# A change to a kernel

A Trainium2 kernel in raw Bass. Each change is traced through the code before it is run; then its result is given, and at the end why.

## The inputs

From the reference program:

~~~python
D_MODEL = 1024
BATCH = 1
SEQ = 1024
DEPTH = 2
DEC_BATCH = 8
DEC_SEQ = 4
PAST_LEN = 8192
PAGE_SIZE = 128
MIX_W = D_MODEL
N_MIXERS = 4
BRANCH_W = MIX_W // N_MIXERS
S5_CH = 16
S5_GROUPS = BRANCH_W // S5_CH
S5_STATE = 64
HGRN_HEADS = 4
HGRN_DK = 64
HGRN_DV = BRANCH_W // HGRN_HEADS
MLSTM_HEADS = 4
MLSTM_DH = BRANCH_W // MLSTM_HEADS
RET_HEADS = 4
RET_DK = 32
RET_DV = BRANCH_W // RET_HEADS
ROPE_BASE = 10000.0
CHUNK = 64
EPS = 1e-6
LOGI_PAD = -1e30
PROJ_SIZES = (
    BRANCH_W, BRANCH_W,
    HGRN_HEADS * HGRN_DK, HGRN_HEADS * HGRN_DK, BRANCH_W, BRANCH_W,
    BRANCH_W, BRANCH_W, BRANCH_W, BRANCH_W, MLSTM_HEADS, MLSTM_HEADS, BRANCH_W,
    RET_HEADS * RET_DK, RET_HEADS * RET_DK, BRANCH_W, BRANCH_W,
)
D_IN = sum(PROJ_SIZES)
kernel_name = 'hymba_style_s5_hgrn2_mlstm_retnet_step'
~~~

The reference program's inputs, by name, type and shape:

~~~text
x_prompt: float32 [1, 1024, 1024]
x_sample: float32 [8, 4, 1024]
state_s5_re: float32 [2, 8, 16, 64]
state_s5_im: float32 [2, 8, 16, 64]
state_hgrn: float32 [2, 8, 4, 64, 64]
state_mlstm_C: float32 [2, 8, 4, 64, 64]
state_mlstm_n: float32 [2, 8, 4, 64]
state_mlstm_m: float32 [2, 8, 4]
state_ret: float32 [2, 8, 4, 32, 64]
norm_w: float32 [2, 1024]
w_in: float32 [2, 1024, 3592]
w_out: float32 [2, 1024, 1024]
final_norm_w: float32 [1024]
s5_lambda_re: float32 [2, 16, 64]
s5_lambda_im: float32 [2, 16, 64]
s5_B_re: float32 [2, 16, 64, 16]
s5_B_im: float32 [2, 16, 64, 16]
s5_C_re: float32 [2, 16, 16, 64]
s5_C_im: float32 [2, 16, 16, 64]
s5_D: float32 [2, 256]
s5_log_dt: float32 [2, 16]
s5_w_glu: float32 [2, 256, 256]
hgrn_lb_logits: float32 [2, 256]
mlstm_b_i: float32 [2, 4]
mlstm_b_f: float32 [2, 4]
~~~

## The kernel

This version passes the check below. Parts that the changes do not touch are left out, as marked.

~~~python
from contextlib import ExitStack
import numpy as np
import concourse.bass as bass
from concourse import mybir
F32 = mybir.dt.float32
F32R = mybir.dt.float32r
U8 = mybir.dt.uint8
ALU = mybir.AluOpType
ACT = mybir.ActivationFunctionType
AX = mybir.AxisListType.X
P = 128
D = 1024
KT = D // P
SEQ, DEPTH, NB, DSEQ = 1024, 2, 8, 4
PAST = 8192
HALF = SEQ // 2
TS = NB * DSEQ
W = HALF + TS
WP = HALF + P
CH = 128
NCH = HALF // CH
WC = 264
D_IN = 3592
EPS = 1e-6
BLOCKS = [
# ... lines 26 to 33 left out
BLOCK = {b[0]: b for b in BLOCKS}
class Signal:
    def __init__(self, nc, ctx, name, keys, unit=1):
        self.sem = ctx.enter_context(nc.semaphore(name))
        self.name, self.unit, self.fired, self.keys = name, unit, set(), list(keys)
        self.value = {k: unit * (i + 1) for i, k in enumerate(self.keys)}
    def inc(self, key):
        assert key in self.value and key not in self.fired, (self.name, key)
        self.fired.add(key)
        return self.sem, self.unit
    def at(self, key):
        return self.sem, self.value[key]
class Chain:
    def __init__(self, nc, ctx, name):
        self.sem, self.n = ctx.enter_context(nc.semaphore(name)), 0
    def inc(self):
        self.n += 1
        return self.sem, 1
    def now(self):
        return self.sem, self.n
class Bank:
    def __init__(self, nc, ctx, name, uses, tensor):
        self.t = tensor
        self.full = Signal(nc, ctx, name + "_full", uses)
        self.free = Signal(nc, ctx, name + "_free", uses)
    def claim(self, pe, key):
        i = self.full.keys.index(key)
        if i:
            pe.wait_ge(*self.free.at(self.full.keys[i - 1]))
def pieces_of_block(n, name):
    odd = n % 2
    kinds = ([(j, m) for j in range(2) for m in range(1 + odd)] if BLOCK[name][3] == "ch"
             else [(t,) for t in range(NCH + odd)])
    return [(n, name) + k for k in kinds]
def weave(a, b):
    def groups(steps):
        out = []
        for x in steps:
            if out and (x[1] in ("A0", "A1", "P", "N", "u", "store") or x[1] is None or isinstance(x[1], tuple) and x[1][0] == "take"):
                out[-1].append(x)
            else:
                out.append([x])
        return out
# ... lines 77 to 88 left out
    def project(n, br, after=None):
        out, late = [], []
        for b in BLOCKS:
            if b[0][:2] == br and br in parts:
                ks = pieces_of_block(n, b[0])
                for k in ks:
                    out += [(("proj", n, b[0]), ("mm", k))] + late
                    late = [(("proj", n, b[0]), ("take", k))]
                late += (after or {}).get(b[0], [])
        return out + late
# ... lines 99 to 121 left out
    def norm(n):
        return [(("norm", n), t) for t in range(NCH + n % 2)]
    def outs(n):
        return [(("out", n), (n, b, t)) for b in range(4) for t in range(NCH + n % 2)]
    def s5set(l):
        return [(("s5set", l), x) for x in ("c", "v", "w", "s")] if "s5" in parts else []
    def s5(n, stages):
        return [(("s5", n), x) for x in stages] if "s5" in parts else []
# ... lines 130 to 150 left out
LEVELS = [64, 32, 16, 8, 4, 2, 1]
NL = len(LEVELS)
SLEV = [2, 1]
DLEV = [16, 8, 4, 2, 1]
DB = 32
CONST = {}
# ... lines 157 to 177 left out
    at, cols = 0, []
    for k, a in parts.items():
        a = np.asarray(a, np.float32)
        full = np.zeros((P, a.shape[1]), np.float32)
# ... lines 182 to 203 left out
def trunk_kernel(nc, inp, out, parts=("hg", "ml", "rt", "s5")):
    plan = make_plan(parts)
    ctx = ExitStack()
    with ctx:
        def sb(name, shape, dt=F32):
            return ctx.enter_context(nc.sbuf_tensor(name, shape, dt))
        def signal(name, keys, unit=1):
            return Signal(nc, ctx, name, keys, unit)
        def tiles_of(n):
            return range(NCH + n % 2)
        def chunk_len(c):
            return CH if c < NCH else TS
        def cols(c):
            return slice(c * CH, c * CH + chunk_len(c))
        def outs_of(n):
            return [(n, b, t) for b in range(4) for t in tiles_of(n)]
# ... lines 220 to 228 left out
        for s, part in plan:
# ... lines 230 to 246 left out
        def decayed_q(c):
            return ex.rearrange("p (a x) -> p a x", a=2) if c < NCH else hq2[:, :, 2 * HALF:2 * W]
        def mix_rows(br, n):
            if br == "hg" and n % 2:
                return [8, 9]
            return {"s5": [0, 1], "hg": [2, 3], "ml": [4, 5], "rt": [6, 7]}[br]
        def mix_order(n):
            return [k for br in ("s5", "hg", "ml", "rt") for k in mix_rows(br, n)]
        score_keys, upd_keys, aux_keys = [], [], []
        for s, part in plan:
# ... lines 257 to 285 left out
        psum = ctx.enter_context(nc.psum_tensor("psum", [P, 8, 512], F32))
        PB = [Bank(nc, ctx, f"proj{i}", [k for k in proj_uses if bank_of[k] == i], psum[:, i, :]) for i in range(3)]
        scores = Bank(nc, ctx, "scores", score_keys, psum[:, 3:5, :])
        outb = Bank(nc, ctx, "outb", mixes, psum[:, 5, :])
        aux = Bank(nc, ctx, "aux", aux_keys, psum[:, 6, :])
        upd = Bank(nc, ctx, "upd", upd_keys, psum[:, 7, :])
        const = sb("const", [P, inp["c_packed"].shape[1]])
        cm = sb("cm", [P, inp["c_masks"].shape[1]], U8)
        def C(name):
            at, rows, width = CONST[name]
            return const[0:rows, at:at + width]
        ident = C("ident")
# ... lines 298 to 311 left out
        ST = sb("ST", [P, 4, CH])
# ... lines 313 to 322 left out
        QE = sb("QE", [P, NL, 2, CH])
# ... lines 324 to 331 left out
            def __init__(self, name, size):
                self.t, self.at, self.size, self.name = sb(name, [P, size]), 0, size, name
            def take(self, *shape, rows=P):
                n = int(np.prod(shape))
                v = self.t[0:rows, self.at:self.at + n]
                self.at += n
                assert self.at <= self.size, (self.name, self.at)
                if len(shape) > 1:
                    names = "abcd"[:len(shape)]
                    v = v.rearrange(f"p ({' '.join(names)}) -> p {' '.join(names)}", **dict(zip(names[1:], shape[1:])))
                return v
        R1, R2 = Carve("r1", 8480), Carve("r2", 10200)
        cm_wide = R1.take(inp["c_masks"].shape[1])
        R1.at = 0
        hq, hk, hcum = R1.take(2 * W), R1.take(2 * W), R1.take(2 * W)
        hv, hgate = R1.take(5, 256), R1.take(5, 256)
        at = R1.at
        E = R1.take(10, 2 * CH)
        R1.at = at
        hf, hu = R1.take(2 * W), R1.take(2 * W)
        R1.at = 0
        rq, rk = R1.take(4, W), R1.take(W)
        rv, rgate = R1.take(5, 256), R1.take(5, 256)
        at = R1.at
        rtab, rtmp = R1.take(4, W), R1.take(2, HALF)
        R1.at = at
# ... lines 358 to 362 left out
        G_, SP_, M_, WK_, A_ = range(5)
        R2.at = 0
# ... lines 365 to 367 left out
        at = R2.at
        ct = [R2.take(8 * 9 * 16) for _ in range(2)]
        R2.at = at
        cWT = R2.take(8, 2, P)
        cK = cW.rearrange("p r q s c -> p (r q s c)")[0:16, :].rearrange("p (g x) -> p g x", g=16)
        R2.at = 0
        ux, U = R2.take(2, W), R2.take(16, 72)
        sG = R2.take(2, 8, 64)
        at = R2.at
        sX, sE = R2.take(2, 8, 65), R2.take(2, 8, 64)
        R2.at = at
        yT = R2.take(2, W)
        R2.at = at + 8 * 65 * 2 + 1024
        sMx = R2.take(16 * P)
        sWT, sT = sMx.rearrange("p (q r x) -> p q r x", q=8, r=2), sMx.rearrange("p (g x) -> p g x", g=16)
        at = R2.at
        sV = R2.take(2, 8, P)
        R2.at = at
        stmp = [R2.take(8, 64) for _ in range(2)]
        R2.at = at
        yg = R2.take(2, W)
        R2.at = at + 2048
        wglu = R2.take(2, 256)
        sX0 = R2.take(2, 8, NB)
        sXf = R2.take(2, 8, NB)
        Yall = sG.rearrange("p r q b -> p (r q b)")
        Ys = sb("Ys", [64, 16, NB])
        gt = U.rearrange("p g b -> p (g b)")[:, 0:2 * W].rearrange("p (j w) -> p j w", j=2)
        s5c = sb("s5c", [P, DEPTH, 3, 8])
        s5v = sb("s5v", [P, 26, 16])
        s5i = sb("s5i", [P, 16], mybir.dt.int32)
        s5x = sb("s5x", [P, 2, 8])
        s5d = sb("s5d", [P, DEPTH, 2])
        s5p = sb("s5p", [P, 2, 16, 9])
        Tm = nc.dram_tensor("Tm", (DEPTH, 16, P, P), F32, kind="Internal").ap()
        WTm = nc.dram_tensor("WTm", (DEPTH, P, 16 * P), F32, kind="Internal").ap()
        VTm = nc.dram_tensor("VTm", (DEPTH, P, 2, 8, P), F32, kind="Internal").ap()
        Em = nc.dram_tensor("Em", (DEPTH, P, 1024), F32, kind="Internal").ap()
        ud = nc.dram_tensor("ud", (256, W), F32, kind="Internal").ap()
        yd = nc.dram_tensor("yd", (256, W), F32, kind="Internal").ap()
        gate_of = {"hg": hgate, "rt": rgate, "ml": mgate}
        x1 = nc.dram_tensor("x1", (SEQ + TS, D), F32, kind="Internal").ap()
        x2 = nc.dram_tensor("x2", (SEQ + TS, D), F32, kind="Internal").ap()
        def x_rows(x, n, t):
            return x[n % 2 * HALF + t * P:n % 2 * HALF + (t + 1) * P, :] if t < NCH else x[SEQ:SEQ + TS, :]
        def x_src(n, t):
            if n >= 2:
                return x_rows(x1, n, t)
            return x_rows(inp["x_prompt"][0], n, t) if t < NCH else inp["x_sample"].rearrange("b s d -> (b s) d")
# ... lines 417 to 443 left out
        hg_mixes = [m for m in mixes if m[0] == "hg"]
# ... lines 445 to 471 left out
        s5n = [s for s in steps if s[0] == "s5"]
# ... lines 473 to 477 left out
        set_dve = signal("set_dve", [s + (i,) for s in s5sets for i in ("E", "V", "W")])
        set_out = signal("set_out", [s + (i,) for s in s5sets for i in range(11)], 16)
        set_zero = signal("set_zero", [(t, l) for t in range(1, 8) for l in range(DEPTH)], 16)
        s5_in = {i: signal(f"s5_in_{i}", s5n, 16) for i in ("E", "W", "G", "T", "V", "Y")}
        s5_u = signal("s5_u", [s + (i,) for s in s5n for i in range(8 + 4 * (s[1] % 2))], 16)
        s5_us = signal("s5_us", s5n, 16)
        s5_xi = signal("s5_xi", [s + (i, b) for s in s5n if s[1] % 2 for i in range(2) for b in range(NB)], 16)
        s5_y = signal("s5_y", [s + (i,) for s in s5n for i in range(8 + 4 * (s[1] % 2))], 16)
        s5_clear = signal("s5_clear", s5n)
        s5_rot = signal("s5_rot", s5n)
        s5_lin = signal("s5_lin", s5n)
        s5_act = signal("s5_act", [s + (i,) for s in s5n for i in ("sq", "tanh")])
        s5_dve = signal("s5_dve", [s + (i,) for s in s5n for i in ("skip", "cube", "gelu", "mixed")])
        s5_out = signal("s5_out", [s + (i, b) for s in s5n if s[1] % 2 for i in range(2) for b in ["p", *range(NB)]], 16)
        def piece_psum(key):
            if BLOCK[key[1]][3] == "ch":
                c0, width = (0, HALF) if key[0] % 2 == 0 else ((0, HALF // 2), (HALF // 2, W - HALF // 2))[key[3]]
                return PB[bank_of[key]].t[:, 0:width], c0, width
            lo, hi = (0, P) if key[2] < NCH else (P - TS, P)
            return PB[bank_of[key]].t[lo:hi, 0:BLOCK[key[1]][2]], key[2], hi - lo
        def before(keys, key, back=1):
            i = keys.index(key)
            return keys[i - back] if i >= back else None
        def split_after(s, part):
            if s[0] == "norm":
                return part == 1 and s[1] == 0
            i = None
            if s[0] == "proj" and part == ("mm", pieces_of_block(*s[1:])[0]):
                i = w_loads.index(s[1:]) + 1
            if s[0] == "out" and part[1:] == (3, 1):
                i = w_loads.index((s[1], "wo", 3)) + 1
            return i is not None and i < len(w_loads) and w_loads[i][1] != "wo"
        def levels(c):
            return LEVELS if c < NCH else SLEV
        def halves(ap, w):
            return ap.rearrange("p (m g w) -> p m g w", g=2, w=w)
        def chunk(buf, c):
            return buf[:, c * 2 * CH:c * 2 * CH + 2 * chunk_len(c)]
        def by_chunk(buf, j, at, ln, rows=slice(0, P)):
            hi = min(at + ln, HALF)
            main = buf[rows, 0:2 * HALF].rearrange("p (c j t) -> p c j t", j=2, t=CH)[:, at // CH:hi // CH, j]
            out = [(main, lambda v: v[:, 0:hi - at].rearrange("p (c t) -> p c t", t=CH))]
            if at + ln > HALF:
                out.append((buf[rows, 2 * HALF + j * TS:2 * HALF + (j + 1) * TS], lambda v: v[:, HALF - at:ln]))
            return out
# ... lines 523 to 525 left out
        def _(sp):
# ... lines 527 to 544 left out
            def load_until(i):
                while loads and len(w_loads) - len(loads) <= i:
                    load_weights()
# ... lines 548 to 560 left out
            def stored(n):
                for s in range(3):
                    ks = [k for k in out_pieces if k[0] <= n and oslot[k] == s]
                    sp.wait_ge(*xo_out[s].at(ks[-1]))
            def norm_weights(n):
                src = inp["final_norm_w"] if n == "final" else inp["norm_w"][n // 2]
                sp.dma_start(normw[:, :], src.rearrange("(o d) -> o d", o=1).broadcast_to([P, D])).then_inc(*nw_in.inc(n))
# ... lines 568 to 571 left out
            sp.dma_start(lb[:, 0:4].rearrange("p (l j) -> p l j", l=2),
                         inp["hgrn_lb_logits"].rearrange("l (j p) -> p l j", p=P)).then_inc(*const_in.inc(2))
            sp.dma_start(gb[:, 0:2], inp["mlstm_b_i"].rearrange("l h -> h l")).then_inc(*const_in.inc(3))
            sp.dma_start(gb[:, 2:4], inp["mlstm_b_f"].rearrange("l h -> h l")).then_inc(*const_in.inc(4))
            load_x((0, 1))
            load_until(1)
            if s5n:
                v3 = lambda i: s5v[:, i, :].rearrange("p (l q) -> p l q", l=DEPTH)
                for l in range(DEPTH):
                    sp.dma_start(v3(0)[:, l], inp["s5_lambda_re"][l].rearrange("(q a) p -> (a p) q", a=2)).then_inc(*vec_in.inc(4 * l))
                    sp.dma_start(v3(1)[:, l], inp["s5_lambda_im"][l].rearrange("(q a) p -> (a p) q", a=2)).then_inc(*vec_in.inc(4 * l + 1))
                    for a in range(2):
                        sp.dma_start(v3(2)[64 * a:64 * a + 64, l], inp["s5_log_dt"][l].rearrange("(o q a) -> a o q", a=2, o=1)[a].broadcast_to([64, 8])
                                     ).then_inc(*vec_in.inc(4 * l + 2 + a))
                sp.dma_start(s5d[:, :, :], inp["s5_D"].rearrange("l (j p) -> p l j", p=P)).then_inc(*vec_in.inc(8))
            def permuted(ap, t):
                a = ap.rearrange("(g c) w -> c g w", c=16)
                return a[:, :, t * 64:(t + 1) * 64] if t < 8 else a[:, :, HALF + (t - 8) * NB:HALF + (t - 7) * NB]
            for s, part in plan:
                if s[0] == "s5set" and part == "c":
                    l = s[1]
                    if l:
                        sp.wait_ge(*s5_dve.at(("s5", 0, "mixed")))
                    for ri, nm in enumerate(("re", "im")):
                        sp.dma_start(cB[:, ri], inp["s5_B_" + nm][l].rearrange("(q a) p c -> (a p) q c", a=2)).then_inc(*set_in.inc(s + (ri,)))
                        for d in range(2):
                            sp.dma_start(cCn[:, ri, :, 64 * d:64 * d + 64], inp["s5_C_" + nm][l].rearrange("(f g) c p -> (g c) f p", f=2)
                                         ).then_inc(*set_in.inc(s + (2 + 2 * ri + d,)))
                    for t in range(1, 8) if l == 0 else ():
                        z = mixT[0:16, :, :].rearrange("p k w -> p (k w)")[:, 0:16 * 16 * t].rearrange("p (g x) -> p g x", g=16)
# ... lines 602 to 616 left out
                elif s[0] == "s5" and part == "u":
# ... lines 618 to 635 left out
                    sp.wait_ge(*s5_us.at(s))
                    sp.wait_ge(*s5_clear.at(s))
                    for t in range(nt):
                        dst = U[16 * t:16 * t + 16, :, 0:64] if t < 8 else U[16 * (t - 4):16 * (t - 3), :, 64:72]
                        sp.dma_start(dst, permuted(ud, t)).then_inc(*s5_u.inc(s + (t,)))
                    if odd:
                        for ri, nm in enumerate(("re", "im")):
                            for b in range(NB):
                                v = inp["state_s5_" + nm][l, b].rearrange("(q a) p -> (a p) q", a=2)
                                sp.dma_start(sX0[:, ri, :, b], v).then_inc(*s5_xi.inc(s + (ri, b)))
                    sp.dma_start(wglu, inp["s5_w_glu"][l].rearrange("(k p) c -> p k c", p=P)).then_inc(*s5_in["G"].inc(s))
                elif s[0] == "s5" and part == "y":
                    n, l = s[1], s[1] // 2
                    sp.wait_ge(*scores.full.at(s + (0,)))
                    if n % 2:
                        sp.wait_ge(*upd.full.at(s + ("w",)))
# ... lines 652 to 654 left out
                elif s[0] == "s5" and part == "s":
# ... lines 656 to 663 left out
                        src = (Yall[16 * t:16 * t + 16, :].rearrange("p (g b) -> p g b", g=16) if t < 8
                               else Ys[16 * (t - 8):16 * (t - 7), :, :])
                        sp.dma_start(permuted(yd, t), src).then_inc(*s5_y.inc(s + (t,)))
                    sp.wait_ge(*s5_y.at(s + (nt - 1,)))
                    sp.dma_start(yT[:, :, 0:Wn], yd[:, 0:Wn].rearrange("(j p) w -> p j w", p=P)).then_inc(*s5_in["Y"].inc(s))
                    if odd:
                        for ri, nm in enumerate(("re", "im")):
                            sp.dma_start(out["p_s5_" + nm][l, 0].rearrange("(q a) p -> (a p) q", a=2), s5x[:, ri, :]).then_inc(*s5_out.inc(s + (ri, "p")))
                            for b in range(NB):
                                sp.dma_start(out["d_s5_" + nm][l, b].rearrange("(q a) p -> (a p) q", a=2), sXf[:, ri, :, b]).then_inc(*s5_out.inc(s + (ri, b)))
                elif s[0] == "norm":
                    n = s[1]
                    if part == 0:
                        if n >= 1:
                            sp.wait_ge(*rot_done.at(n - 1))
                        if n >= 2:
# ... lines 680 to 686 left out
                elif s[0] == "proj" and part == ("mm", pieces_of_block(*s[1:])[0]):
                    n = s[1]
                    load_until(w_loads.index(s[1:]) + 2)
                    if s[2] == "ml_ifg" and n % 2:
                        if n // 2:
                            sp.wait_ge(*pre_dve.at(("mlpre", n - 2, 0)))
                        sp.dma_start(m0[:, :], inp["state_mlstm_m"][n // 2].rearrange("b h -> h b")).then_inc(*m_in.inc(n // 2))
                    if s[2] == "rt_qk":
                        m = [m for m in hg_mixes if m[1] == n]
                        if m:
                            sp.wait_ge(*y_done.at(m[-1]))
                        else:
                            sp.wait_ge(*PB[bank_of[("norm", n, tiles_of(n)[-1], 1)]].full.at(("norm", n, tiles_of(n)[-1], 1)))
                        sp.dma_start(rtab, inp["c_rot"][n % 2].rearrange("p (k w) -> p k w", k=4)).then_inc(*tab_in.inc(n))
                elif s[0] == "mlpre" and part == "store" and s[1] % 2:
                    l = s[1] // 2
# ... lines 703 to 780 left out
        def _(pool):
# ... lines 782 to 786 left out
            def split_low():
                b = blocks.pop(0)
                prev = before(in_blocks, b, 2)
                if prev is not None:
                    pool.wait_ge(*PB[bank_of[last_piece[prev]]].full.at(last_piece[prev]))
                pool.wait_ge(*whi_done.at(b))
                width = BLOCK[b[1]][2]
                nc.gpsimd.tensor_tensor(wlo[:, hslot[b], :, 0:width], wraw[:, wslot[b], :, 0:width],
                                        whi[:, hslot[b], :, 0:width].bitcast(F32), ALU.subtract).then_inc(*wlo_done.inc(b))
            def power(k):
                s = tslot[k]
                pool.wait_ge(*ssq_done.at(k))
                nc.gpsimd.tensor_scalar(rstd[:, s:s + 1], ssq[:, s:s + 1], 1.0 / D, EPS, ALU.mult, ALU.add).then_inc(*pool_done.inc())
                pool.wait_ge(*pool_done.now())
                nc.gpsimd.tensor_tensor(rstd[:, s:s + 1], rstd[:, s:s + 1], epow[:, 0:1], ALU.pow).then_inc(*rstd_done.inc(k))
            for s, part in plan:
# ... lines 803 to 821 left out
                elif s in mixes and part == "N":
                    T = chunk_len(s[2])
# ... lines 824 to 831 left out
        def _(act):
# ... lines 833 to 835 left out
            def split_high():
                b = blocks.pop(0)
                prev = before(in_blocks, b, 2)
                if prev is not None:
                    act.wait_ge(*PB[bank_of[last_piece[prev]]].full.at(last_piece[prev]))
                act.wait_ge(*wr_in[wslot[b]].at(b))
                width = BLOCK[b[1]][2]
                nc.scalar.activation(whi[:, hslot[b], :, 0:width], wraw[:, wslot[b], :, 0:width], ACT.Copy).then_inc(*whi_done.inc(b))
            def square_sum(k):
                act.wait_ge(*xt_in[tslot[k]].at(k))
                prev = before(all_tiles, k, 2)
                if prev is not None:
                    act.wait_ge(*rstd_done.at(prev))
                r = P if k[1] != (NCH if k[0] != "final" else 2 * NCH) else TS
                if before(all_tiles, k):
                    act.wait_ge(*ssq_done.at(before(all_tiles, k)))
                nc.scalar.activation(th[0:r, :, :].rearrange("p a b -> p (a b)"), xt[0:r, tslot[k], :], ACT.Square,
                                     accum_out=ssq[0:r, tslot[k]:tslot[k] + 1]).then_inc(*ssq_done.inc(k))
# ... lines 854 to 857 left out
            def take_piece(k):
# ... lines 859 to 890 left out
                elif name == "ml_q":
                    act.wait_ge(*ml_clear.at(n))
                    for par in range(2):
                        r = slice(par * 64, par * 64 + 64)
                        nc.scalar.activation(mq[r, 2 * k[2] + par, at:at + ln], ps[r, :], ACT.Copy).then_inc(
                            *(done if par else act_done.inc()))
                elif name == "ml_k":
                    nc.scalar.activation(mk[:, k[2], at:at + ln], ps, ACT.Copy, scale=0.125).then_inc(*done)
                elif name == "ml_v":
                    nc.scalar.activation(mvv[0:ln, at, :, 0:64], ps.rearrange("p (h v) -> p h v", h=4), ACT.Copy).then_inc(*done)
                elif name == "ml_o":
                    nc.scalar.activation(mo[0:ln, at, :], ps, ACT.Tanh, scale=0.5).then_inc(*done)
                elif name == "s5_x":
                    hi = min(at + ln, HALF)
                    parts_ = [(at, hi, 8, 0)] + [(HALF, W, DSEQ, HALF)] * (at + ln > HALF)
                    for a, e, tau, base in parts_:
                        size = HALF if base == 0 else TS
                        dst = ux[:, k[2], base:base + size].rearrange("p (t b) -> p t b", t=tau)[:, :, (a - base) // tau:(e - base) // tau]
                        nc.scalar.activation(dst, ps[:, a - at:e - at].rearrange("p (b t) -> p t b", t=tau), ACT.Copy).then_inc(
                            *(done if a == parts_[-1][0] else act_done.inc()))
                elif name in ("hg_i", "rt_v"):
                    nc.scalar.activation((hv if name == "hg_i" else rv)[0:ln, at, :], ps, ACT.Copy).then_inc(*done)
            for s, part in plan:
                if s[0] == "norm":
# ... lines 915 to 924 left out
                    for g in range(2):
                        u = ("norm", n, t, g)
                        act.wait_ge(*PB[bank_of[u]].full.at(u))
                        nc.scalar.activation(hhi[:, 4 * g:4 * g + 4, t * P:t * P + r],
                                             PB[bank_of[u]].t.rearrange("p (k c) -> p k c", k=4)[:, :, 0:r],
                                             ACT.Copy).then_inc(*hhi_done.inc((n, t, g)))
                if split_after(s, part):
                    split_high()
                if s[0] == "proj" and part[0] == "take":
                    take_piece(part[1])
                elif s[0] == "s5set" and part == "c":
# ... lines 936 to 944 left out
                    for ri in range(2):
                        for f in range(2):
                            for a in range(2):
                                src = aux.t[64 * a:64 * a + 64, (2 * ri + f) * P:(2 * ri + f + 1) * P].rearrange("p (q a c) -> p q a c", q=4, a=2)[:, :, a, :]
                                fin = ri == f == a == 1
                                nc.scalar.activation(cCT[64 * a:64 * a + 64, ri, 4 * f:4 * f + 4, :], src, ACT.Copy).then_inc(
                                    *(aux.free.inc(s + ("C",)) if fin else act_done.inc()))
                elif s[0] == "s5set" and part == "w":
                    for ri in range(2):
                        act.wait_ge(*scores.full.at(s + (ri,)))
                        for b in range(2):
                            nc.scalar.activation(cWT[:, 4 * b:4 * b + 4, ri, :], scores.t[:, b, :].rearrange("p (q x) -> p q x", q=4), ACT.Copy).then_inc(
                                *(scores.free.inc(s + (ri,)) if b else act_done.inc()))
                    for r in range(2):
                        act.wait_ge(*scores.full.at(s + (2 + r,)))
                        for a in range(2):
                            dst = cK.rearrange("p (q a) x -> p q a x", a=2)[:, 4 * r:4 * r + 4, a, :]
                            nc.scalar.activation(dst, scores.t[0:16, a, :].rearrange("p (q x) -> p q x", q=4), ACT.Copy).then_inc(
                                *(scores.free.inc(s + (2 + r,)) if a else act_done.inc()))
                elif s[0] == "s5" and part == "y":
                    n = s[1]
                    odd = n % 2
                    k = s + (1,)
                    act.wait_ge(*scores.full.at(k))
                    if odd:
                        act.wait_ge(*aux.full.at(s + ("y",)))
                    Yv = Yall.rearrange("p (q a b) -> p q a b", q=8, a=2)
                    Ysv = Ys.rearrange("p (q a) b -> p q a b", a=2)
                    for a in range(2):
                        nc.scalar.activation(Yv[:, :, a, :], scores.t[:, a, :].rearrange("p (q b) -> p q b", q=8), ACT.Copy).then_inc(
                            *(scores.free.inc(k) if a else act_done.inc()))
                    if odd:
                        act.wait_ge(*upd.full.at(s + ("y",)))
                        nc.scalar.activation(Ysv[:, :, 0, :], upd.t[0:64, 0:8 * NB].rearrange("p (q b) -> p q b", q=8), ACT.Copy).then_inc(*upd.free.inc(s + ("y",)))
                        nc.scalar.activation(Ysv[:, :, 1, :], aux.t[0:64, 0:8 * NB].rearrange("p (q b) -> p q b", q=8), ACT.Copy).then_inc(*aux.free.inc(s + ("y",)))
                elif s[0] == "s5" and part == "g":
                    Wn = HALF + TS * (s[1] % 2)
                    act.wait_ge(*s5_dve.at(s + ("skip",)))
                    nc.scalar.activation(gt[:, :, 0:Wn], yT[:, :, 0:Wn], ACT.Square).then_inc(*s5_act.inc(s + ("sq",)))
                    act.wait_ge(*s5_dve.at(s + ("cube",)))
# ... lines 985 to 1037 left out
                elif s in mixes and part == "A0":
                    n, c = s[1:]
                    T = chunk_len(c)
# ... lines 1041 to 1069 left out
                elif s in mixes and part == "B0":
                    br, n, c = s
                    T = chunk_len(c)
# ... lines 1073 to 1104 left out
                elif s in mixes and part == "D":
                    br, n, c = s
                    T = chunk_len(c)
# ... lines 1108 to 1114 left out
        def _(dve):
            keep_phase = []
            def settle():
                dve.wait_ge(*dve_done.now())
# ... lines 1119 to 1134 left out
            def scale_rows(k):
                sl = tslot[k]
                r = P if k[1] != (NCH if k[0] != "final" else 2 * NCH) else TS
                dve.wait_ge(*rstd_done.at(k))
                nc.vector.scalar_tensor_tensor(xt[0:r, sl, :], xt[0:r, sl, :], rstd[0:r, sl:sl + 1], normw[0:r, :],
                                               ALU.mult, ALU.mult).then_inc(*h_done.inc(k))
# ... lines 1141 to 1186 left out
            for s, part in plan:
# ... lines 1188 to 1222 left out
                    def tt(o, a, b, op):
                        nc.vector.tensor_tensor(o, a, b, op).then_inc(*dve_done.inc())
# ... lines 1225 to 1240 left out
                    def ts(o, a, x, y, op0, op1=None):
                        (nc.vector.tensor_scalar(o, a, x, y, op0, op1) if op1 is not None else nc.vector.tensor_scalar(o, a, x, None, op0)).then_inc(*dve_done.inc())
                        settle()
# ... lines 1244 to 1262 left out
                        def less_turns(ph):
                            ts(T2, ph, 1 / (2 * np.pi), 12582912.0, ALU.mult, ALU.add)
                            ts(T2, T2, -12582912.0, None, ALU.add)
                            for piece in (6.28125, 2 * np.pi - 6.28125):
                                nc.vector.scalar_tensor_tensor(ph, T2, -piece, ph, ALU.mult, ALU.add).then_inc(*dve_done.inc())
                                settle()
# ... lines 1269 to 1373 left out
                elif s[0] == "s5" and part == "w":
                    n, l = s[1], s[1] // 2
                    odd = n % 2
                    def tt(o, a, b, op, inc=None):
                        nc.vector.tensor_tensor(o, a, b, op).then_inc(*(inc or dve_done.inc()))
                    if not odd:
                        if n:
                            dve.wait_ge(*s5_out.at(("s5", n - 1, 1, NB - 1)))
                        nc.vector.memset(s5x[:, :, :], 0.0).then_inc(*dve_done.inc())
                    wr, wi = (scores.t[:, i, :].rearrange("p (q b) -> p q b", q=8) for i in range(2))
                    Er, Ei = sE[:, 0], sE[:, 1]
                    t, u = stmp
                    dve.wait_ge(*s5_in["E"].at(s))
                    dve.wait_ge(*scores.full.at(s + (0,)))
# ... lines 1388 to 1398 left out
                    for i in range(2):
                        for q in range(8):
                            nc.vector.tensor_tensor_scan(sG[:, i, q, :], s5c[:, l, 2, q:q + 1].broadcast_to([P, 64]), sG[:, i, q, :],
                                                         s5x[:, i, q:q + 1], ALU.mult, ALU.add).then_inc(*dve_done.inc())
                    nc.vector.tensor_copy(sX[:, :, :, 0], s5x[:, :, :]).then_inc(*dve_done.inc())
                    settle()
                    tt(t, Er, sG[:, 0], ALU.mult)
# ... lines 1406 to 1410 left out
                    tt(u, Ei, sG[:, 0], ALU.mult)
                    settle()
                    tt(sX[:, 1, :, 1:65], t, u, ALU.subtract)
                    settle()
                    nc.vector.tensor_copy(s5x[:, :, :], sX[:, :, :, 64]).then_inc(*dve_done.inc())
                    if odd:
                        dve.wait_ge(*s5_xi.at(s + (1, NB - 1)))
                        dve.wait_ge(*upd.full.at(s + ("w",)))
                        A = [s5c[:, l, i, :].rearrange("p (q o) -> p q o", o=1).broadcast_to([P, 8, NB]) for i in range(2)]
                        t8, u8 = (x[:, :, 0:NB] for x in stmp)
                        ws = upd.t[:, 0:16 * NB].rearrange("p (r q b) -> p r q b", r=2, q=8)
                        for i, op in ((0, ALU.subtract), (1, ALU.add)):
                            settle()
                            tt(t8, A[0], sX0[:, i], ALU.mult)
                            tt(u8, A[1], sX0[:, 1 - i], ALU.mult)
                            settle()
                            tt(sXf[:, i], t8, u8, op)
                        settle()
                        tt(sXf, sXf, ws, ALU.add, upd.free.inc(s + ("w",)))
                        dve.wait_ge(*upd.free.at(s + ("w",)))
                    settle()
                    nc.vector.memset(small[0:1, 57:58], 0.0).then_inc(*s5_rot.inc(s))
                elif s[0] == "s5" and part == "g":
                    n, l = s[1], s[1] // 2
                    Wn = HALF + TS * (n % 2)
# ... lines 1436 to 1521 left out
                    def per_chunk(slot, lo, hi, w):
                        return rows[:, slot, lo:hi].rearrange("p (c w) -> p c w", w=w)
# ... lines 1524 to 1542 left out
                elif s in mixes and part == "A1":
# ... lines 1544 to 1549 left out
                    nc.vector.tensor_copy(hdec[:, c % 2, :, 0:nb], E[:, 8, 0:2 * T].rearrange("p (j t) -> p j t", j=2)[:, :, L - 1:T:L]).then_inc(*dve_done.inc())
                    for i, w in enumerate(levels(c)):
                        ks = [halves(v, w)[:, :, 0] for v in (E[:, i, 0:2 * T], chunk(hk, c))]
                        nc.vector.tensor_tensor(ks[0], ks[0], ks[1], ALU.mult).then_inc(*dve_done.inc())
                    nc.vector.tensor_tensor(E[:, 7, 0:2 * T], E[:, 7, 0:2 * T], chunk(hk, c), ALU.mult).then_inc(*dve_done.inc())
                    dve.wait_ge(*hg_pad.at(n))
                    q2 = hq2[:, :, c * 2 * CH:c * 2 * CH + 2 * T]
                    for i, w in enumerate(levels(c)):
                        e2 = E[:, i, 0:2 * T].rearrange("p (o m g w) -> p o m g w", o=1, g=2, w=w)[:, :, :, 1].broadcast_to([P, 2, T // w, w])
                        nc.vector.tensor_tensor(QE[:, i, :, 0:T].rearrange("p a (m w) -> p a m w", w=w), e2,
                                                q2.rearrange("p a (m g w) -> p a m g w", g=2, w=w)[:, :, :, 1], ALU.mult).then_inc(*dve_done.inc())
                    settle()
                    nc.vector.memset(small[0:1, 61:62], 0.0).then_inc(*hg_prod.inc(s))
                    if prev:
                        dve.wait_ge(*outb.full.at(prev))
                    nc.vector.tensor_tensor(decayed_q(c), E[:, 8, 0:2 * T].rearrange("p (o x) -> p o x", o=1).broadcast_to([P, 2, 2 * T]),
                                            q2, ALU.mult).then_inc(*hg_qd.inc(s))
                elif s in hg_mixes and part == "P":
                    c = s[2]
                    T = chunk_len(c)
# ... lines 1570 to 1573 left out
                    if c == NCH:
                        dve.wait_ge(*outb.full.at(before(mixes, s)))
                    dve.wait_ge(*scores.full.at(s + (0,)))
                    ls = DLEV if c < NCH else SLEV
# ... lines 1578 to 1593 left out
                elif s in mixes and part == "B0" and s[0] != "hg":
                    br, n, c = s
                    T = chunk_len(c)
                    prev = before(mixes, s)
                    stt = ST if c < NCH else STs
                    if prev:
                        dve.wait_ge(*outb.full.at(prev))
                    if br == "rt":
                        dve.wait_ge(*scores.full.at(s + (0,)))
# ... lines 1603 to 1617 left out
                elif s in mixes and part == "N":
# ... lines 1619 to 1662 left out
                    if nb == 1:
# ... lines 1664 to 1668 left out
                        else:
                            S = S_hg if br == "hg" else S_ml
# ... lines 1671 to 1724 left out
        def _(pe):
            pe.wait_ge(*const_in.at(4))
            pe.wait_ge(*pool_setup.at("all"))
            for s, part in plan:
# ... lines 1729 to 1774 left out
                elif s[0] == "s5set" and part == "w":
                    pe.wait_ge(*set_dve.at(s + ("W",)))
                    for ri in range(2):
                        scores.claim(pe, s + (ri,))
                        for q in range(8):
                            mm = nc.tensor.transpose(scores.t[:, q // 4, q % 4 * P:(q % 4 + 1) * P], cW[:, ri, q].rearrange("p s c -> p (s c)"), ident)
                        mm.then_inc(*scores.full.inc(s + (ri,)))
                    for r in range(2):
                        scores.claim(pe, s + (2 + r,))
# ... lines 1784 to 1790 left out
                elif s[0] == "s5" and part == "w":
# ... lines 1792 to 1802 left out
                    if odd:
                        upd.claim(pe, s + ("w",))
                        for ri in range(2):
                            for q in range(8):
                                for a in range(2):
                                    mm = nc.tensor.matmul(upd.t[64 * a:64 * a + 64, (8 * ri + q) * NB:(8 * ri + q + 1) * NB], sWT[:, q, ri, 64 * a:64 * a + 64],
                                                          U[:, 2 * q + a, 64:72], start=True, stop=True)
                        mm.then_inc(*upd.full.inc(s + ("w",)))
                elif s[0] == "s5" and part == "y":
                    odd = s[1] % 2
                    pe.wait_ge(*s5_in["T"].at(s))
                    pe.wait_ge(*s5_in["V"].at(s))
                    pe.wait_ge(*s5_rot.at(s))
                    scores.claim(pe, s + (1,))
# ... lines 1817 to 1819 left out
                            o = scores.t[:, a, q * 64:(q + 1) * 64]
                            nc.tensor.matmul(o, sT[:, 2 * q + a, :], U[:, 2 * q + a, 0:64], start=True, stop=False)
                            nc.tensor.matmul(o, sV[h, 0, q, :], sX[h, 0, q, 0:64], start=False, stop=False)
                            mm = nc.tensor.matmul(o, sV[h, 1, q, :], sX[h, 1, q, 0:64], start=False, stop=True)
                    mm.then_inc(*scores.full.inc(s + (1,)))
                    if odd:
                        for a, bank in enumerate((upd, aux)):
                            bank.claim(pe, s + ("y",))
                            h = slice(64 * a, 64 * a + 64)
                            for q in range(8):
                                o = bank.t[0:64, q * NB:(q + 1) * NB]
                                nc.tensor.matmul(o, sT[:, 2 * q + a, 64:128], U[:, 2 * q + a, 64:72], start=True, stop=False)
                                nc.tensor.matmul(o, sV[h, 0, q, 0:64], sX0[h, 0, q, :], start=False, stop=False)
                                mm = nc.tensor.matmul(o, sV[h, 1, q, 0:64], sX0[h, 1, q, :], start=False, stop=True)
# ... lines 1834 to 1869 left out
                    def v(h):
                        if br == "ml":
                            return mvv[0:T, c, h, :]
                        return (hv if br == "hg" else rv)[0:T, c, h * 64:h * 64 + 64]
                    def q(h):
                        if br == "hg":
                            return decayed_q(c)[:, h % 2, h // 2 * T:h // 2 * T + T]
                        return (rq if br == "rt" else mq)[:, h, cc]
                    def state(h, b=None):
                        j = 0 if br == "rt" else h // 2
                        if b is not None:
                            return sst[:, j, b, 0:dv]
                        return S_rt[:, :] if br == "rt" else (S_hg if br == "hg" else S_ml)[:, j, :]
# ... lines 1883 to 1886 left out
                            def score(o, i, k0, kn, q0, qn):
                                return nc.tensor.matmul(o.rearrange("p (a x) -> p a x", a=2), E[:, i, k0:k0 + kn], QE[:, i, :, q0:q0 + qn], start=True, stop=True)
# ... lines 1889 to 2004 left out
                elif s in mixes and part == "D":
                    br, n, c = s
                    T = chunk_len(c)
# ... lines 2008 to 2031 left out
OUTPUTS = {
# ... lines 2033 to 2040 left out
def kernel(**inputs):
    import concourse.bacc as bacc
    from concourse.bass_utils import run_bass_kernel_spmd
    nc = bacc.Bacc("TRN2", target_bir_lowering=False, num_devices=1, dynamic_dma_scratch_size=1024)
    packed, masks, rot = constants()
    arrays = {"c_packed": packed, "c_masks": masks, "c_rot": rot}
    arrays.update({k: np.ascontiguousarray(v) for k, v in inputs.items()})
    inp = {k: nc.dram_tensor("in_" + k, a.shape, mybir.dt.from_np(a.dtype), kind="ExternalInput").ap() for k, a in arrays.items()}
    out = {k: nc.dram_tensor("out_" + k, shape, F32, kind="ExternalOutput").ap() for k, shape in OUTPUTS.items()}
    trunk_kernel(nc, inp, out)
    r = run_bass_kernel_spmd(nc, [{"in_" + k: a for k, a in arrays.items()}], core_ids=[0])
    return tuple(r.results[0]["out_" + k] for k in OUTPUTS)
~~~

## The check

Each version is built for the chip and then run in the instruction-level simulator with its race detector on. The run must end, and the outputs must be finite and agree with the reference within bounds. A version can fail by a data race, a semaphore race, a deadlock, NaN or inf, wrong values, a read of memory that it has not written, or a refusal by the build. The simulator fills memory that was never written with NaN and refuses most reads of bytes that still belong to an earlier tile. The race detector takes semaphore waits and drains, with what follows from them, as order. Queue order serves between TensorE's matmuls and transposes, except in the row-tile case below; on another engine it does not order a compute instruction's write after an earlier compute instruction's read, whatever the distance. It also counts as data races, when nothing orders them, two engines on one PSUM bank and 32-partition quadrant, reads included; two matmuls from different row tiles of one tiling mode into one bank and quadrant; and two Pool instructions in which different Q7 cores both read or both write the same 16 partitions, the cores being counted from each operand's start partition. A wait on an engine's compute instruction covers its earlier compute instructions. Most reads of SBUF or PSUM bytes last written under another tensor's name are refused, padding included.

## Change 1, to the kernel above

~~~diff
--- before.py
+++ after.py
@@ -390,6 +390,7 @@
         wglu = R2.take(2, 256)
         sX0 = R2.take(2, 8, NB)
         sXf = R2.take(2, 8, NB)
+        state_rows = QE.rearrange("p l a t -> p (l a t)")[:, 0:6 * P].rearrange("p (k r x) -> p k r x", k=3, r=2)
         Yall = sG.rearrange("p r q b -> p (r q b)")
         Ys = sb("Ys", [64, 16, NB])
         gt = U.rearrange("p g b -> p (g b)")[:, 0:2 * W].rearrange("p (j w) -> p j w", j=2)
@@ -481,14 +482,16 @@
         s5_in = {i: signal(f"s5_in_{i}", s5n, 16) for i in ("E", "W", "G", "T", "V", "Y")}
         s5_u = signal("s5_u", [s + (i,) for s in s5n for i in range(8 + 4 * (s[1] % 2))], 16)
         s5_us = signal("s5_us", s5n, 16)
-        s5_xi = signal("s5_xi", [s + (i, b) for s in s5n if s[1] % 2 for i in range(2) for b in range(NB)], 16)
+        s5_xi = signal("s5_xi", [s + (i,) for s in s5n if s[1] % 2 for i in range(2)], 16)
+        s5_x0 = signal("s5_x0", [s for s in s5n if s[1] % 2])
+        s5_rows = signal("s5_rows", [s + (i,) for s in s5n if s[1] % 2 for i in ("d", "p")])
         s5_y = signal("s5_y", [s + (i,) for s in s5n for i in range(8 + 4 * (s[1] % 2))], 16)
         s5_clear = signal("s5_clear", s5n)
         s5_rot = signal("s5_rot", s5n)
         s5_lin = signal("s5_lin", s5n)
         s5_act = signal("s5_act", [s + (i,) for s in s5n for i in ("sq", "tanh")])
         s5_dve = signal("s5_dve", [s + (i,) for s in s5n for i in ("skip", "cube", "gelu", "mixed")])
-        s5_out = signal("s5_out", [s + (i, b) for s in s5n if s[1] % 2 for i in range(2) for b in ["p", *range(NB)]], 16)
+        s5_out = signal("s5_out", [s + (i, b) for s in s5n if s[1] % 2 for i in range(2) for b in "dp"], 16)
         def piece_psum(key):
             if BLOCK[key[1]][3] == "ch":
                 c0, width = (0, HALF) if key[0] % 2 == 0 else ((0, HALF // 2), (HALF // 2, W - HALF // 2))[key[3]]
@@ -639,10 +642,10 @@
                         dst = U[16 * t:16 * t + 16, :, 0:64] if t < 8 else U[16 * (t - 4):16 * (t - 3), :, 64:72]
                         sp.dma_start(dst, permuted(ud, t)).then_inc(*s5_u.inc(s + (t,)))
                     if odd:
+                        sp.wait_ge(*outb.full.at([m for m in hg_mixes if m[1] == n][-1]))
                         for ri, nm in enumerate(("re", "im")):
-                            for b in range(NB):
-                                v = inp["state_s5_" + nm][l, b].rearrange("(q a) p -> (a p) q", a=2)
-                                sp.dma_start(sX0[:, ri, :, b], v).then_inc(*s5_xi.inc(s + (ri, b)))
+                            v = inp["state_s5_" + nm][l].rearrange("b (q a) p -> (b q) (a p)", a=2)
+                            sp.dma_start(state_rows[0:64, 0, ri, :], v).then_inc(*s5_xi.inc(s + (ri,)))
                     sp.dma_start(wglu, inp["s5_w_glu"][l].rearrange("(k p) c -> p k c", p=P)).then_inc(*s5_in["G"].inc(s))
                 elif s[0] == "s5" and part == "y":
                     n, l = s[1], s[1] // 2
@@ -667,10 +670,10 @@
                     sp.wait_ge(*s5_y.at(s + (nt - 1,)))
                     sp.dma_start(yT[:, :, 0:Wn], yd[:, 0:Wn].rearrange("(j p) w -> p j w", p=P)).then_inc(*s5_in["Y"].inc(s))
                     if odd:
+                        sp.wait_ge(*s5_rows.at(s + ("p",)))
                         for ri, nm in enumerate(("re", "im")):
-                            sp.dma_start(out["p_s5_" + nm][l, 0].rearrange("(q a) p -> (a p) q", a=2), s5x[:, ri, :]).then_inc(*s5_out.inc(s + (ri, "p")))
-                            for b in range(NB):
-                                sp.dma_start(out["d_s5_" + nm][l, b].rearrange("(q a) p -> (a p) q", a=2), sXf[:, ri, :, b]).then_inc(*s5_out.inc(s + (ri, b)))
+                            sp.dma_start(out["d_s5_" + nm][l].rearrange("b (q a) p -> (b q) (a p)", a=2), state_rows[0:64, 1, ri, :]).then_inc(*s5_out.inc(s + (ri, "d")))
+                            sp.dma_start(out["p_s5_" + nm][l, 0].rearrange("(q a) p -> q (a p)", a=2), state_rows[0:8, 2, ri, :]).then_inc(*s5_out.inc(s + (ri, "p")))
                 elif s[0] == "norm":
                     n = s[1]
                     if part == 0:
@@ -961,6 +964,10 @@
                             dst = cK.rearrange("p (q a) x -> p q a x", a=2)[:, 4 * r:4 * r + 4, a, :]
                             nc.scalar.activation(dst, scores.t[0:16, a, :].rearrange("p (q x) -> p q x", q=4), ACT.Copy).then_inc(
                                 *(scores.free.inc(s + (2 + r,)) if a else act_done.inc()))
+                elif s in s5_x0.value and part == "w":
+                    act.wait_ge(*upd.full.at(s + ("w",)))
+                    nc.scalar.activation(sX0.rearrange("p r q b -> p r b q"), upd.t[:, P:2 * P].rearrange("p (r b q) -> p r b q", r=2, b=NB),
+                                         ACT.Copy).then_inc(*s5_x0.inc(s))
                 elif s[0] == "s5" and part == "y":
                     n = s[1]
                     odd = n % 2
@@ -975,6 +982,8 @@
                             *(scores.free.inc(k) if a else act_done.inc()))
                     if odd:
                         act.wait_ge(*upd.full.at(s + ("y",)))
+                        nc.scalar.activation(state_rows[0:64, 1], upd.t[0:64, P:3 * P].rearrange("p (r x) -> p r x", r=2), ACT.Copy).then_inc(*s5_rows.inc(s + ("d",)))
+                        nc.scalar.activation(state_rows[0:8, 2], aux.t[0:8, P:3 * P].rearrange("p (r x) -> p r x", r=2), ACT.Copy).then_inc(*s5_rows.inc(s + ("p",)))
                         nc.scalar.activation(Ysv[:, :, 0, :], upd.t[0:64, 0:8 * NB].rearrange("p (q b) -> p q b", q=8), ACT.Copy).then_inc(*upd.free.inc(s + ("y",)))
                         nc.scalar.activation(Ysv[:, :, 1, :], aux.t[0:64, 0:8 * NB].rearrange("p (q b) -> p q b", q=8), ACT.Copy).then_inc(*aux.free.inc(s + ("y",)))
                 elif s[0] == "s5" and part == "g":
@@ -1378,7 +1387,7 @@
                         nc.vector.tensor_tensor(o, a, b, op).then_inc(*(inc or dve_done.inc()))
                     if not odd:
                         if n:
-                            dve.wait_ge(*s5_out.at(("s5", n - 1, 1, NB - 1)))
+                            dve.wait_ge(*s5_out.at(("s5", n - 1, 1, "p")))
                         nc.vector.memset(s5x[:, :, :], 0.0).then_inc(*dve_done.inc())
                     wr, wi = (scores.t[:, i, :].rearrange("p (q b) -> p q b", q=8) for i in range(2))
                     Er, Ei = sE[:, 0], sE[:, 1]
@@ -1414,7 +1423,7 @@
                     settle()
                     nc.vector.tensor_copy(s5x[:, :, :], sX[:, :, :, 64]).then_inc(*dve_done.inc())
                     if odd:
-                        dve.wait_ge(*s5_xi.at(s + (1, NB - 1)))
+                        dve.wait_ge(*s5_x0.at(s))
                         dve.wait_ge(*upd.full.at(s + ("w",)))
                         A = [s5c[:, l, i, :].rearrange("p (q o) -> p q o", o=1).broadcast_to([P, 8, NB]) for i in range(2)]
                         t8, u8 = (x[:, :, 0:NB] for x in stmp)
@@ -1553,6 +1562,8 @@
                         nc.vector.tensor_tensor(ks[0], ks[0], ks[1], ALU.mult).then_inc(*dve_done.inc())
                     nc.vector.tensor_tensor(E[:, 7, 0:2 * T], E[:, 7, 0:2 * T], chunk(hk, c), ALU.mult).then_inc(*dve_done.inc())
                     dve.wait_ge(*hg_pad.at(n))
+                    if c == 0 and ("s5", n - 1, 1, "p") in s5_out.value:
+                        dve.wait_ge(*s5_out.at(("s5", n - 1, 1, "p")))
                     q2 = hq2[:, :, c * 2 * CH:c * 2 * CH + 2 * T]
                     for i, w in enumerate(levels(c)):
                         e2 = E[:, i, 0:2 * T].rearrange("p (o m g w) -> p o m g w", o=1, g=2, w=w)[:, :, :, 1].broadcast_to([P, 2, T // w, w])
@@ -1807,6 +1818,9 @@
                                 for a in range(2):
                                     mm = nc.tensor.matmul(upd.t[64 * a:64 * a + 64, (8 * ri + q) * NB:(8 * ri + q + 1) * NB], sWT[:, q, ri, 64 * a:64 * a + 64],
                                                           U[:, 2 * q + a, 64:72], start=True, stop=True)
+                        for ri in range(2):
+                            pe.wait_ge(*s5_xi.at(s + (ri,)))
+                            mm = nc.tensor.transpose(upd.t[:, P + 64 * ri:P + 64 * ri + 64], state_rows[0:64, 0, ri, :], ident[0:64, 0:64])
                         mm.then_inc(*upd.full.inc(s + ("w",)))
                 elif s[0] == "s5" and part == "y":
                     odd = s[1] % 2
@@ -1823,8 +1837,12 @@
                             mm = nc.tensor.matmul(o, sV[h, 1, q, :], sX[h, 1, q, 0:64], start=False, stop=True)
                     mm.then_inc(*scores.full.inc(s + (1,)))
                     if odd:
+                        upd.claim(pe, s + ("y",))
+                        aux.claim(pe, s + ("y",))
+                        for ri in range(2):
+                            nc.tensor.transpose(aux.t[0:8, P + P * ri:2 * P + P * ri], s5x[:, ri, :], ident)
+                            nc.tensor.transpose(upd.t[0:64, P + P * ri:2 * P + P * ri], sXf[:, ri].rearrange("p q b -> p b q"), ident)
                         for a, bank in enumerate((upd, aux)):
-                            bank.claim(pe, s + ("y",))
                             h = slice(64 * a, 64 * a + 64)
                             for q in range(8):
                                 o = bank.t[0:64, q * NB:(q + 1) * NB]
~~~

### Trace

1. Hunks in order.
 - `state_rows`: a new view of `QE`, columns 0 to 767, as [P, 3, 2, 128].
 - Signals: `s5_xi` goes from 16 keys per odd step to 2 (unit 16). `s5_x0` and `s5_rows` are new. `s5_out` keys become (i, "d"/"p").
 - SP "u": a wait on `outb.full` of the last hg mix, then two loads into `state_rows[0:64, 0, ri, :]` replace sixteen into `sX0`.
 - SP "s": a wait on `s5_rows`, then four stores from `state_rows`.
 - ACT "w": copies `upd` columns 128 to 255 into `sX0`.
 - ACT "y": copies `upd` and `aux` columns 128 to 383 into `state_rows`.
 - DVE: the memset guard gets its new key, `s5_xi` is replaced by `s5_x0`, and A1 gets a wait on `s5_out`.
 - PE "w": two waits on `s5_xi` and two transposes into `upd`.
 - PE "y": both claims come first, then four transposes.

2. Does the view fit? `QE` holds 7·2·128 = 1792 columns and 6·128 = 768 are used. It keeps the tensor `QE`, so no second name owns the bytes. No SBUF is added.

3. Shapes of the load. `"b (q a) p -> (b q) (a p)"` gives 64 rows of 128 values. The transpose gives [128, 64] with column b·8+q. ACT reads it as `"p (r b q) -> p r b q"` with b=8 and writes `sX0` viewed as `p r b q`. Partition a·64+p is what the removed load gave, so the values agree.

4. Shapes of the stores. `s5x[:, ri, :]` is [128, 8], transposed to [8, 128], rows q. `sXf[:, ri]` in b, q order becomes 64 rows (b q). Both match the DRAM views. In "y", each bank uses columns 0 to 63 for results and 128 to 383 for rows; in "w", `upd` uses 0 to 127 and 128 to 255. All are below 512.

5. Can the bank's `start=True` spoil anything? In "y" the transposes are complete before the accumulating groups open, and clearing bits keeps data. In "w" every write is complete by itself. Data survives.

6. Row tiles in "w": the older matmuls contract 128 rows with 64 output columns; the new transposes contract 64 rows with 128 columns, both at row 0. These are two tiling modes, not two row tiles of one mode. In "y" the new transposes contract 128 rows, so they add no row tile of their own.

7. Do ACT and DVE meet on bank `upd` in "w"? ACT reads after `upd.full(s, "w")`. DVE passes `dve.wait_ge(*s5_x0.at(s))` before its read of `ws`, so ACT's read is finished. DVE's last add increments `upd.free`, and `upd.claim(pe, s + ("y",))` waits for the use before it. That order holds. In "y" only ACT reads the two banks, its new copies standing before the `free` increments.

8. `sX0` and its readers. DVE waits on `s5_x0`. PE "y" waits on `s5_rot`, which DVE increments after that wait. At n=3 ACT overwrites `sX0` after `upd.full` of n=3, which follows PE's reads of n=1 in order. DVE's n=1 reads precede `upd.free`, which PE passed.

9. The `QE` bytes. The load waits for `outb.full` of the last hg mix of n; that increment covers PE's earlier reads of `QE`. ACT's writes in "y" follow through `s5_xi`, PE and `upd.full`. The next hg write of `QE`, n=2, c=0, waits for `s5_out` of ("s5", 1, 1, "p"), the last of the four keys, value 64. That covers the stores.

10. Stores: `s5_rows.at(s + ("p",))` is ACT's second increment and covers the first. The DVE memset of `s5x` waits for the last `s5_out` key, so all four stores and PE's earlier transposes are done.

11. Can SP's new wait deadlock? It needs the last hg mix of n to stand early enough in the plan relative to "u". `make_plan` and `weave` are only partly printed, so this order remains unseen. The claims in PE "y" merely move `aux` earlier; its previous user does not depend on this `upd` use.

12. Now the `s5_xi` values. Keys for n=1 are (.., 0) and (.., 1), values 16 and 32; for n=3, 48 and 64. SP issues both loads back to back:
 `sp.dma_start(state_rows[0:64, 0, ri, :], v).then_inc(*s5_xi.inc(s + (ri,)))`
 with no wait between, on one semaphore. Can PE's first wait, `s5_xi.at(s + (0,))` = 16, be met by something other than load 0?

13. The Trainium skill's DMA page says that completion is not FIFO per issuing engine and that, with two DMAs in flight on one semaphore, a wait for 16·(k+1) can pass before DMA k has landed, because DMA k+1's engine completions fill the count. Here load 1 may add some of its sixteen before load 0 is done. At n=3, where the first wait is for 48, PE may then transpose `state_rows[0:64, 0, 0, :]` before it is complete. The "w" matmuls before it do not depend on load 0.

14. Was this so earlier? The removed consumer waited on `(1, NB - 1)`, the last of its sixteen, so the full count was needed. The new first wait is at an intermediate value. The second wait, 32, is sound, but it comes after the first transpose. At n=3 the value 48 repeats the fault.

15. Other waits at intermediate values among the new signals: `s5_x0` and `s5_rows` are incremented by one engine in order, and `s5_out` is awaited at its last key of the step. Only the wait for ri=0 is exposed.

16. Weighing. The certain finding is a wait, for 48 at n=3, that increments of two unordered DMAs can meet. The data race on the load's bytes follows from it, but the wait itself is the first thing reported. The unseen plan order leaves a smaller chance of deadlock. The forecast is a semaphore race on `s5_xi`; a pass would need the detector to take DMAs of one queue as completing in order.

Verdict before the run: it fails with a semaphore race (chance of passing: 13 in 100).

### Result

The version was refused by the build.

~~~text
AssertionError: matmul: the stationary operand (lhsT) lowers to [[10200, 128], [1, 8], [8, 8]], which must be a [K, M] pattern with exactly one free dimension (got 3 dims including the partition dim); slice or rearrange lhsT so its free dims merge (the compiler back end: "RHS AP can only have one free dimension")
  line 2068, in kernel: trunk_kernel(nc, inp, out)
  line 1735, in trunk_kernel: @block.tensor
  line 1844, in _: nc.tensor.transpose(upd.t[0:64, P + P * ri:2 * P + P * ri], sXf[:, ri].rearrange("p q b -> p b q"), ident)
~~~

## Trying a fix

The message rejects the stationary operand at line 1844, the change's transpose of `sXf[:, ri]`. In `[[10200, 128], [1, 8], [8, 8]]`, 10200 is the row width of `R2` and 128 the partitions. Then b has step 1 and q step 8, because `R2.take(2, 8, NB)` keeps q outside b while the transpose asks for b outside q. These two free dimensions cannot merge. The other new transposes read contiguous runs of 8 and 128. A repair must store `sXf` with b outside q; reordering at the store would need more DMAs. A permuted view leaves the vector code's shapes unchanged. Behind this stands the fault of steps 12 to 14: both loads increment `s5_xi`, so at n=3 the wait for 48 does not prove load 0 complete. That wait is mended too, by requiring 32 or 64.

~~~diff
--- before.py
+++ after.py
@@ -390,5 +390,5 @@
         wglu = R2.take(2, 256)
         sX0 = R2.take(2, 8, NB)
-        sXf = R2.take(2, 8, NB)
+        sXf = R2.take(2, NB, 8).rearrange("p r b q -> p r q b")
         state_rows = QE.rearrange("p l a t -> p (l a t)")[:, 0:6 * P].rearrange("p (k r x) -> p k r x", k=3, r=2)
         Yall = sG.rearrange("p r q b -> p (r q b)")
@@ -1820,5 +1820,5 @@
                                                           U[:, 2 * q + a, 64:72], start=True, stop=True)
                         for ri in range(2):
-                            pe.wait_ge(*s5_xi.at(s + (ri,)))
+                            pe.wait_ge(*s5_xi.at(s + (1,)))
                             mm = nc.tensor.transpose(upd.t[:, P + 64 * ri:P + 64 * ri + 64], state_rows[0:64, 0, ri, :], ident[0:64, 0:64])
                         mm.then_inc(*upd.full.inc(s + ("w",)))
@@ -1842,5 +1842,5 @@
                         for ri in range(2):
                             nc.tensor.transpose(aux.t[0:8, P + P * ri:2 * P + P * ri], s5x[:, ri, :], ident)
-                            nc.tensor.transpose(upd.t[0:64, P + P * ri:2 * P + P * ri], sXf[:, ri].rearrange("p q b -> p b q"), ident)
+                            nc.tensor.transpose(upd.t[0:64, P + P * ri:2 * P + P * ri], sXf[:, ri].rearrange("p q b -> p (b q)"), ident)
                         for a, bank in enumerate((upd, aux)):
                             h = slice(64 * a, 64 * a + 64)
~~~

The stationary operand becomes 64 columns of step 1, and row b·8+q still matches the store. `sXf` keeps its 128 columns, so the space total stands. The vector writes now use three free dimensions, as the `QE` products already do. Both transposes wait for the full count of the two loads, with no added increment. The remaining risks are the unseen plan order behind SP's `outb.full` wait and a left-out line that names an old `s5_out` key. Chance of passing: 70 in 100.

The patched version passed the check.

The run confirms that the merged operand builds and that the patched program passes, simulated only, not on a chip. The patch cures the refusal; the `s5_xi` hunk was not tested alone. It gives up overlapping load 1 with transpose 0, which one semaphore per load would keep. Three corrections: "must" is too strong, since copying `sXf` in b, q order into contiguous columns before the transpose would also give one free dimension; "more DMAs" is not shown by the printed lines; and only the last add writes three unmerged free dimensions, whereas the `QE` products' outputs merge.

## Why change 1 failed

The deciding rule is the builder's, stated in its message: a stationary operand has exactly one free dimension, and a transpose's input is one. Before the change `sXf` was no matmul operand. DVE wrote it and SP stored it one b at a time, so its order of q and b met no such rule. The `s5_xi` wait was likewise safe before, since the consumer asked for the step's full count.

On a chip. The build refuses this version, so no program exists and nothing reaches a chip.

The trace in hindsight. Step 4 checked that `sXf[:, ri]` "in b, q order becomes 64 rows (b q)" and stopped at the element order. No step wrote down the steps and counts of the view. `R2.take(2, 8, NB)` beside `"p q b -> p b q"` gives both free dimensions. That they may not stay two follows from the builder's rule.

Step 16 was false in rank. It expected the `s5_xi` wait to be "the first thing reported", whereas the build stopped before any wait ran.

The suspicion of steps 12 to 14 is sound for the wait for 48, at n=3, by the DMA page and by the order of the increments: load 1's are ordered neither after PE's wait nor after load 0's. No run tested it alone. In the patched version both transposes wait with `pe.wait_ge(*s5_xi.at(s + (1,)))`, the full count of the step.

To carry over. When a change adds a transpose or matmul whose stationary operand is a rearranged or sliced view, write out the view's steps and counts and check that the free dimensions merge into one. A correct element order does not show that they do.
